# A change to a kernel

A Trainium2 kernel in Tile for eight cores. Each change is traced through the code before it is run; then its result is given, and at the end why.

## The inputs

From the reference program:

~~~python
D_MODEL = 2048
BATCH = 1
SEQ = 512
DEPTH = 2
N_REC = (DEPTH + 1) // 2
N_ATT = DEPTH // 2
RG_WIDTH = 2048
RG_HEADS = 8
RG_BLOCK = RG_WIDTH // RG_HEADS
CONV_WIDTH = 4
RG_C = 8.0
HG_HEADS = 16
HG_DK = 128
HG_DV = 128
HG_QK = HG_HEADS * HG_DK
HG_WIDTH = HG_HEADS * HG_DV
HG_CHUNK = 64
REC_IN = 2 * RG_WIDTH + 2 * HG_QK + 2 * HG_WIDTH
REC_OUT = RG_WIDTH + HG_WIDTH
REC_SPLITS = (RG_WIDTH, 2 * RG_WIDTH, 2 * RG_WIDTH + HG_QK,
              2 * RG_WIDTH + 2 * HG_QK, 2 * RG_WIDTH + 2 * HG_QK + HG_WIDTH)
ATT_HEADS = 8
ATT_DH = 128
ATT_QK = ATT_HEADS * 2 * ATT_DH
ATT_WIDTH = ATT_HEADS * 2 * ATT_DH
ATT_IN = 2 * ATT_QK + 2 * ATT_WIDTH
ATT_SPLITS = (ATT_QK, 2 * ATT_QK, 2 * ATT_QK + ATT_WIDTH)
ATT_BLOCK = 128
ROPE_DIM = ATT_DH // 4
ROPE_THETA = 500000.0
NORM_EPS = 1e-6
SUBLN_EPS = 1e-5
kernel_name = 'hybrid_rglru_hgrn2_diffattn'
_drawn_inputs = setup_float32
def setup_float32(seed: int = 0) -> dict:
    key = jax.random.key(0)
    ks = jax.random.split(key, 24)
    f32 = jnp.float32
    def nrm(k, shape, scale):
        return jax.random.normal(k, shape, f32) * scale
    u = jax.random.uniform(ks[10], (N_REC, RG_WIDTH), f32, 0.9, 0.999)
    a0 = u ** (1.0 / RG_C)
    rg_lambda = jnp.log(a0) - jnp.log1p(-a0)
    return {
        'x': nrm(ks[0], (BATCH, SEQ, D_MODEL), 1.0),
        'rec_norm': 1.0 + nrm(ks[1], (N_REC, D_MODEL), 0.01),
        'rec_w_in': nrm(ks[2], (N_REC, D_MODEL, REC_IN), D_MODEL ** -0.5),
        'rg_conv_w': nrm(ks[3], (N_REC, CONV_WIDTH, RG_WIDTH), CONV_WIDTH ** -0.5),
        'rg_conv_b': nrm(ks[4], (N_REC, RG_WIDTH), 0.01),
        'rg_w_gate_a': nrm(ks[5], (N_REC, RG_HEADS, RG_BLOCK, RG_BLOCK), RG_BLOCK ** -0.5),
        'rg_b_gate_a': nrm(ks[6], (N_REC, RG_WIDTH), 0.01),
        'rg_w_gate_x': nrm(ks[7], (N_REC, RG_HEADS, RG_BLOCK, RG_BLOCK), RG_BLOCK ** -0.5),
        'rg_b_gate_x': nrm(ks[8], (N_REC, RG_WIDTH), 0.01),
        'rg_lambda': rg_lambda,
        'hg_lb': nrm(ks[11], (N_REC, HG_QK), 0.5),
        'hg_out_norm': 1.0 + nrm(ks[12], (N_REC, HG_DV), 0.01),
        'rec_w_out': nrm(ks[13], (N_REC, REC_OUT, D_MODEL), REC_OUT ** -0.5),
        'att_norm': 1.0 + nrm(ks[14], (N_ATT, D_MODEL), 0.01),
        'att_w_in': nrm(ks[15], (N_ATT, D_MODEL, ATT_IN), D_MODEL ** -0.5),
        'att_q_norm': 1.0 + nrm(ks[16], (N_ATT, ATT_DH), 0.01),
        'att_k_norm': 1.0 + nrm(ks[17], (N_ATT, ATT_DH), 0.01),
        'att_lambda': nrm(ks[18], (N_ATT, 4, ATT_DH), 0.1),
        'att_sub_norm': 1.0 + nrm(ks[19], (N_ATT, 2 * ATT_DH), 0.01),
        'att_w_out': nrm(ks[20], (N_ATT, ATT_WIDTH, D_MODEL), ATT_WIDTH ** -0.5),
    }
def setup_float32(seed=0):
    import zlib
    import numpy as np
    out = dict(_drawn_inputs(seed))
    spreads = {}
    factors = {'rec_norm': 7.506,
     'rg_b_gate_a': 8.0,
     'rg_b_gate_x': 8.0,
     'hg_out_norm': 8.0,
     'att_norm': 8.0,
     'att_q_norm': 8.0,
     'att_k_norm': 8.0,
     'att_lambda': 2.699,
     'att_sub_norm': 8.0}
    for name, (base, spread) in spreads.items():
        noise = np.random.default_rng([zlib.crc32(name.encode()), seed]).standard_normal(out[name].shape)
        drawn = base * np.exp(spread * noise) if base else spread * noise
        out[name] = __import__('jax').numpy.asarray(drawn.astype(out[name].dtype))
    for name, factor in factors.items():
        out[name] = (out[name] * factor).astype(out[name].dtype)
    return out
def setup_inputs():
    return {k: jnp.asarray(v).astype(jnp.bfloat16) for k, v in setup_float32(0).items()}
~~~

## The kernel

This version passes the check below. Parts that the changes do not touch are left out, as marked.

~~~python
import math
import numpy as np
import concourse.bass as bass
from concourse import mybir
AF = mybir.ActivationFunctionType
OP = mybir.AluOpType
AX = mybir.AxisListType
BF = mybir.dt.bfloat16
F16 = mybir.dt.float16
F32 = mybir.dt.float32
U8 = mybir.dt.uint8
T = 512
D = 2048
GROUPS = [list(range(8))]
LAM_INIT = 0.8 - 0.6 * math.exp(-0.3)
HSCALE = 1.0 / 16.0
def input_shard_spec():
    ax = ("core_a", "core_b", "hbm")
    return {
        "rg_conv_w": (None, None, ax),
        "rg_conv_b": (None, ax),
        "rg_w_gate_a": (None, ax, None, None),
# ... lines 23 to 30 left out
def _level_masks():
# ... lines 32 to 39 left out
    for i, m in enumerate(ms):
        out[:, i, :, :] = np.tile(m.astype(np.uint8), (4, 1))[:, None, :]
    return out.reshape(128, 6 * 256)
def _rope_tables():
    half = 16
# ... lines 45 to 52 left out
def kernel(tc, ins, outs):
# ... lines 54 to 56 left out
    V, S, G, PE, SY = nc.vector, nc.scalar, nc.gpsimd, nc.tensor, nc.sync
    out = outs[0]
    x = ins["x"]
    ET = mybir.EngineType
# ... lines 61 to 67 left out
    pid = SY.partition_id()
    with contextlib.ExitStack() as es:
        cst = es.enter_context(tc.tile_pool(name="cst", bufs=1))
        wp = es.enter_context(tc.tile_pool(name="wp", bufs=1))
        psA = es.enter_context(tc.tile_pool(name="psA", bufs=4, space=bass.MemoryType.PSUM))
        psB = es.enter_context(tc.tile_pool(name="psB", bufs=4, space=bass.MemoryType.PSUM))
        l0 = es.enter_context(contextlib.ExitStack())
        w0 = l0.enter_context(tc.tile_pool(name="w0", bufs=1))
        def mm_ps():
            return psA.tile([128, 512], F32, name="mm", tag="mm")
        def aux_ps(dt=F32, n=512):
            return psB.tile([128, n], dt, name="aux", tag="aux")
        ident = cst.tile([128, 128], BF, name="ident")
        prow = cst.tile([48, 128], BF, name="prow")
        lamrow = cst.tile([2, 128], BF, name="lamrow")
        xt = [w0.tile([128, D], BF, name="xt", tag="s4", bufs=9) for _ in range(4)]
        w_in = ins["rec_w_in"]
        gw = {}
        def wload(name, gi, halves=1):
            w_t = wp.tile([128, 16, 256], BF, name=f"w_{name}", tag="w8", bufs=6)
            v = w_in[0, :, bass.ds(pid * 256 + gi * 2048, 256)].rearrange("(k p) c -> p k c", p=128)
            n = 16 // halves
            for i in range(halves):
                SY.dma_start(out=w_t[:, i * n:(i + 1) * n, :], in_=v[:, i * n:(i + 1) * n, :])
            gw[name] = w_t
        S.dma_start(out=ident[:], in_=c_eye[:, :])
        S.dma_start(out=prow[0:16, :], in_=ins["rec_norm"][0, :].rearrange("(k p) -> k p", p=128))
        S.dma_start(out=lamrow[:], in_=ins["rg_lambda"][0, :].rearrange("(m p) -> m p", p=128))
        for j in range(4):
            SY.dma_start(out=xt[j][:], in_=x[0, j * 128:(j + 1) * 128, :])
        wload("f", 3, halves=2)
        def vec_rows(r0, ap, n):
            SY.dma_start(out=prow[r0:r0 + n, :], in_=ap)
        vec_rows(16, ins["rg_conv_w"][0, :, :].rearrange("t (m p) -> (t m) p", p=128), 8)
        vec_rows(24, ins["rg_conv_b"][0, :].rearrange("(m p) -> m p", p=128), 2)
        vec_rows(26, ins["rg_b_gate_a"][0, :].rearrange("(m p) -> m p", p=128), 2)
        vec_rows(28, ins["rg_b_gate_x"][0, :].rearrange("(m p) -> m p", p=128), 2)
        vec_rows(30, ins["hg_out_norm"][0:1, :], 1)
        vec_rows(31, ins["att_norm"][0, :].rearrange("(m p) -> m p", p=128), 2)
        NR = 33
        wload("q", 2)
        lvlm = cst.tile([128, 6, 256], U8, name="lvlm")
        SY.dma_start(out=lvlm[:], in_=c_lvl[:, :].rearrange("p (a b) -> p a b", a=6))
        wload("x", 0)
        wga = cst.tile([128, 2, 256], BF, name="wga")
        wgx = cst.tile([128, 2, 256], BF, name="wgx")
        SY.dma_start(out=wga[:], in_=ins["rg_w_gate_a"][0, 0, :, :].rearrange("(k p) c -> p k c", p=128))
        SY.dma_start(out=wgx[:], in_=ins["rg_w_gate_x"][0, 0, :, :].rearrange("(k p) c -> p k c", p=128))
        wload("hg", 5)
        wload("rg", 1)
        wload("v", 4)
        xown = cst.tile([128, 4, 256], BF, name="xown")
        SY.dma_start(out=xown[:], in_=x[0, :, bass.ds(pid * 256, 256)].rearrange("(j p) c -> p j c", p=128))
        wo = wp.tile([128, 32, 256], BF, name="wo")
        SY.dma_start(out=wo[:, 0:16, :], in_=ins["rec_w_out"][0, 0:2048, :].rearrange("(k p) c -> p k c", p=128))
        SY.dma_start(out=wo[:, 16:32, :], in_=ins["rec_w_out"][0, 2048:4096, :].rearrange("(k p) c -> p k c", p=128))
        maskb_t = cst.tile([128, 128], BF, name="maskb_t")
        SY.dma_start(out=maskb_t[:], in_=c_maskb[:, :])
        rope = cst.tile([128, 4, 2, 32], F32, name="rope")
        SY.dma_start(out=rope[:], in_=c_rope[:, :].rearrange("p (a b c) -> p a b c", a=4, b=2))
        gqk = cst.tile([128, 2, 128], BF, name="gqk")
        for i, nm in enumerate(("att_q_norm", "att_k_norm")):
            SY.dma_start(out=gqk[:, i, :], in_=ins[nm][0, :].partition_broadcast(128))
        gsub = cst.tile([128, 256], BF, name="gsub")
        SY.dma_start(out=gsub[:], in_=ins["att_sub_norm"][0, :].partition_broadcast(128))
        alam = cst.tile([128, 4, 128], BF, name="alam")
        SY.dma_start(out=alam[:], in_=ins["att_lambda"][0, :, :].rearrange("a b -> (a b)").partition_broadcast(128).rearrange("p (a b) -> p a b", a=4))
        awo = wp.tile([128, 16, 256], BF, name="awo")
        SY.dma_start(out=awo[:], in_=ins["att_w_out"][0, :, :].rearrange("(k p) c -> p k c", p=128))
        w_at = ins["att_w_in"]
        ones_bf = cst.tile([128, 128], BF, name="ones_bf")
        V.memset(ones_bf[:], 1.0)
        wz = cst.tile([128, 512], BF, name="wz")
        V.memset(wz[:], 0.0)
        nhalf = cst.tile([128, 4], F32, name="nhalf")
        G.memset(nhalf[:], -0.5)
        def const_col(v, name):
            t_ = cst.tile([128, 1], F32, name=name)
            V.memset(t_[:], v)
            return t_
# ... lines 148 to 151 left out
        for _ in range(12):
            wps = mm_ps()
            PE.matmul(wps[:], lhsT=wz[:, 0:128], rhs=wz[:], start=True, stop=True)
        splr = cst.tile([2, 128], BF, name="splr")
        S.activation(splr[:], lamrow[:], AF.Softplus, scale=-1.0)
        p_ps = aux_ps(BF, 128)
        PE.transpose(p_ps[:, 0:16], prow[0:16, :], ident[0:16, 0:16])
        PE.transpose(p_ps[:, 16:18], splr[:], ident[0:2, 0:2])
        grec = cst.tile([128, 16], F32, name="grec")
        V.tensor_copy(grec[:], p_ps[:, 0:16])
        sp4 = cst.tile([128, 2], F32, name="sp4")
        V.tensor_scalar(sp4[:], p_ps[:, 16:18], 4.0, None, OP.mult)
        sp4n = cst.tile([128, 2], F32, name="sp4n")
        V.tensor_scalar(sp4n[:], p_ps[:, 16:18], -4.0, None, OP.mult)
        hTq = [wp.tile([128, 8, 512], F16, name=f"hT{i}", tag="h8", bufs=2) for i in range(2)]
        hT = [hTq[k // 8][:, k % 8, :] for k in range(16)]
        ss = cst.tile([128, 4, 2], F32, name="ss")
        rstd = cst.tile([128, 4], F32, name="rstd")
        sq1 = w0.tile([128, 1024], BF, name="sq1")
        sq2 = w0.tile([128, 1024], BF, name="sq2")
        diags = []
        for j in range(4):
            S.activation(sq1[:], xt[j][:, 0:1024], AF.Square, accum_out=ss[:, j, 0:1])
            V.scalar_tensor_tensor(sq2[:], xt[j][:, 1024:2048], 1.0, xt[j][:, 1024:2048], OP.mult, OP.mult, accum_out=ss[:, j, 1:2])
            ms = cst.tile([128, 1], F32, name=f"ms{j}")
            V.tensor_tensor(ms[:], ss[:, j, 0:1], ss[:, j, 1:2], OP.add)
            V.tensor_scalar(ms[:], ms[:], 1.0 / D, 1e-6, OP.mult, OP.add)
            G.tensor_tensor(rstd[:, j:j + 1], ms[:], nhalf[:, 0:1], OP.pow)
            dg = cst.tile([128, 128], F16, name=f"dg{j}")
            V.tensor_scalar(dg[:], ident[:], rstd[:, j:j + 1], None, OP.mult)
            diags.append(dg)
        Sall = w0.tile([128, 2, 2688], F16, name="Sall")
        G.memset(Sall[:], 0.0)
        for hf in range(2):
            for kb in range(8):
                tp = aux_ps()
                for q in range(2):
                    k = kb * 2 + q
                    for jj in range(2):
                        j = hf * 2 + jj
                        PE.matmul(tp[:, q * 256 + jj * 128:q * 256 + jj * 128 + 128], lhsT=xt[j][:, k * 128:(k + 1) * 128], rhs=diags[j][:], start=True, stop=True)
                for q in range(2):
                    k = kb * 2 + q
                    dst = hT[k][:, hf * 256:hf * 256 + 256]
                    if q == 0:
                        V.tensor_scalar(dst, tp[:, 0:256], grec[:, k:k + 1], None, OP.mult)
                    else:
                        S.activation(dst, tp[:, 256:512], AF.Copy, scale=grec[:, k:k + 1])
        def proj_cm(name, m, mid=None):
            ps = mm_ps()
            for k in range(16):
                if k == 8 and mid is not None:
                    mid()
                PE.matmul(ps[:], lhsT=gw[name][:, k, m * 128:(m + 1) * 128], rhs=hT[k][:], start=(k == 0), stop=(k == 15))
            return ps
        def big(name, dt=F32):
            return w0.tile([128, 1024], dt, name=name, tag="s4", bufs=9)
        def half(m):
            return slice(m * 512, (m + 1) * 512)
        Tt = big("Tt")
        KG = big("KG")
        for m in range(2):
            ps = proj_cm("f", m)
            S.activation(KG[:, half(m)], ps[:], AF.Sigmoid, scale=-1.0)
            S.activation(Tt[:, half(m)], ps[:], AF.Sigmoid)
        p_ps2 = aux_ps(BF, 128)
        PE.transpose(p_ps2[:, 0:NR], prow[0:NR, :], ident[0:NR, 0:NR])
        pc = cst.tile([128, NR], F32, name="pc")
        V.tensor_copy(pc[:], p_ps2[:, 0:NR])
        cw = lambda tap, m: pc[:, 16 + tap * 2 + m:17 + tap * 2 + m]
        cb = lambda m: pc[:, 24 + m:25 + m]
        hb = cst.tile([128, 4], F32, name="hb")
        V.tensor_scalar(hb[:], pc[:, 26:30], 0.5, None, OP.mult)
        gatt = cst.tile([128, 2], F32, name="gatt")
        V.tensor_scalar(gatt[:], pc[:, 31:33], HSCALE, None, OP.mult)
        qs = big("qs")
        QF = big("QF")
        qb = w0.tile([128, 1024], BF, name="qb", tag="mx", bufs=3)
        kb_ = w0.tile([128, 1024], BF, name="kb_", tag="mx", bufs=3)
        for m in range(2):
            ps = proj_cm("q", m)
            S.activation(qs[:, half(m)], ps[:], AF.Silu)
            V.tensor_tensor(QF[:, half(m)], qs[:, half(m)], Tt[:, half(m)], OP.mult)
            V.tensor_copy(kb_[:, half(m)], KG[:, half(m)])
            V.tensor_copy(qb[:, half(m)], qs[:, half(m)])
        acc = w0.tile([128, 256], F16, name="acc")
        Sv = Sall[:, :, 0:2560].rearrange("p h (i c) -> p h i c", c=640)
        Sv1 = Sall[:, :, 128:2688].rearrange("p h (i c) -> p h i c", c=1280)
        def small_level(idx, kt, qt):
# ... lines 241 to 250 left out
        def level_prep(h):
            n = 1024 // (2 * h)
            mx = w0.tile([128, 1024], BF, name="mxl", tag="mx", bufs=3)
# ... lines 254 to 258 left out
            if h < 256:
# ... lines 260 to 263 left out
                Tn = w0.tile([128, 512], F32, name="Tn", tag="Tn", bufs=2)
# ... lines 265 to 298 left out
        pend = []
        hs = [1, 2, 4, 8, 16, 32, 64, 128, 256]
        def level_step():
            if pend:
                level_mm(*pend.pop())
            if hs:
                h = hs.pop(0)
                pend.append((h, level_prep(h)))
        xc = [w0.tile([128, 512], F16, name=f"xc{m}") for m in range(2)]
        def conv(m, ps):
            cacc = w0.tile([128, 512], F32, name="cacc", tag="cacc", bufs=2)
            V.tensor_scalar(cacc[:], ps[:], cw(3, m), cb(m), OP.mult, OP.add)
            for sft in (1, 2):
                V.scalar_tensor_tensor(cacc[:, sft:], ps[:, 0:512 - sft], cw(3 - sft, m), cacc[:, sft:], OP.mult, OP.add)
            V.tensor_copy(xc[m][:, 0:3], cacc[:, 0:3])
            V.scalar_tensor_tensor(xc[m][:, 3:], ps[:, 0:509], cw(0, m), cacc[:, 3:], OP.mult, OP.add)
        def first_levels():
            level_step()
            small_level(0, kb_, qb)
        ps = proj_cm("x", 0, mid=first_levels)
        conv(0, ps)
        ps = proj_cm("x", 1, mid=level_step)
        conv(1, ps)
        level_step()
        sgh = [w0.tile([128, 512], F16, name=f"sgh{m}") for m in range(2)]
        for m in range(2):
            ps = proj_cm("hg", m, mid=level_step)
            S.activation(sgh[m][:], ps[:], AF.Silu)
            level_step()
        thr = big("thr")
        ix = big("ix")
        wt = big("wt")
        def gates(m):
            ps = mm_ps()
            for k in range(2):
                PE.matmul(ps[:], lhsT=wga[:, k, m * 128:(m + 1) * 128], rhs=xc[k][:], start=(k == 0), stop=(k == 1))
            S.activation(thr[:, half(m)], ps[:], AF.Tanh, scale=0.5, bias=hb[:, m:m + 1])
            ps = mm_ps()
            for k in range(2):
                PE.matmul(ps[:], lhsT=wgx[:, k, m * 128:(m + 1) * 128], rhs=xc[k][:], start=(k == 0), stop=(k == 1))
            S.activation(ix[:, half(m)], ps[:], AF.Tanh, scale=0.5, bias=hb[:, 2 + m:3 + m])
            S.activation(wt[:, half(m)], thr[:, half(m)], AF.Tanh, scale=sp4[:, m:m + 1], bias=sp4[:, m:m + 1])
            V.scalar_tensor_tensor(ix[:, half(m)], ix[:, half(m)], 1.0, xc[m][:], OP.add, OP.mult)
        gates(0)
        sgr = [w0.tile([128, 512], F16, name=f"sgr{m}") for m in range(2)]
        for m in range(2):
            ps = proj_cm("rg", m, mid=level_step)
            S.activation(sgr[m][:], ps[:], AF.Silu)
            if m == 0:
                gates(1)
            level_step()
        while pend or hs:
            level_step()
        for g in range(4):
            src = acc[32 * g:32 * g + 32, :].rearrange("p (h i c) -> p h i c", h=2, i=4)
            dst = Sv[32 * g:32 * g + 32, :, :, 32 * g:32 * g + 32]
            V.tensor_copy(dst, src)
        yall = [wp.tile([128, 8, 512], F16, name=f"yall{i}", tag="w8", bufs=6) for i in range(4)]
        class Coll:
            def __init__(self, dsts, **kw):
                self.st = contextlib.ExitStack()
                self.cc = self.st.enter_context(tc.collective(replica_groups=GROUPS, shared_outs=list(dsts), sems=len(dsts), **kw))
                self.dsts = list(dsts)
                self.i = 0
            def send(self, src, pat="R p f -> S p R f"):
                d, s = self.dsts[self.i], self.cc.sems[self.i]
                inc = self.cc.remote_dma_broadcast_einops(d, src, remote_sem=s, repeat=pat)
                self.cc.wait_inc(s, inc, acquire=[d])
                self.i += 1
            def close(self):
                self.st.close()
        YO = (2, 0, 3, 1)
        cy = Coll([yall[i][:] for i in YO])
        aw = {}
        def awload(name, gi):
            w_t = wp.tile([128, 16, 256], BF, name=f"aw_{name}", tag="w8", bufs=6)
            SY.dma_start(out=w_t[:], in_=w_at[0, :, bass.ds(pid * 256 + gi * 2048, 256)].rearrange("(k p) c -> p k c", p=128))
            aw[name] = w_t
        awload("q", 0)
        S.preload_act_table_set("natural_log_exp_and_others")
        ya = [w0.tile([128, 512], F16, name=f"ya{m}") for m in range(2)]
        yb = [w0.tile([128, 512], F16, name=f"yb{m}") for m in range(2)]
        def recur(m):
            l1 = w0.tile([128, 512], F32, name="l1", tag="rgt", bufs=4)
            l2 = w0.tile([128, 512], F32, name="l2", tag="rgt", bufs=4)
            a_ = w0.tile([128, 512], F32, name="a_", tag="rgt", bufs=4)
            h_ = w0.tile([128, 512], F32, name="h_", tag="rgt", bufs=4)
            S.activation(l1[:], wt[:, half(m)], AF.Ln, scale=0.5, bias=c_tiny[:])
            S.activation(l2[:], wt[:, half(m)], AF.Ln, scale=1.0, bias=c_one[:])
            V.tensor_tensor(l1[:], l1[:], l2[:], OP.subtract)
            S.activation(a_[:], thr[:, half(m)], AF.Exp, scale=sp4n[:, m:m + 1], bias=sp4n[:, m:m + 1])
            S.activation(l1[:], l1[:], AF.Exp, scale=0.5)
            V.tensor_tensor(l1[:], l1[:], ix[:, half(m)], OP.mult)
            V.tensor_tensor_scan(h_[:], a_[:], l1[:], 0.0, OP.mult, OP.add)
            V.tensor_tensor(ya[m][:], h_[:], sgr[m][:], OP.mult)
            cy.send(ya[m][:])
        vt = w0.tile([128, 2, 512], F16, name="vt")
        def vproj(hd):
            ps = mm_ps()
            for j in range(4):
                for k in range(16):
                    PE.matmul(ps[:, j * 128:j * 128 + 128], lhsT=hT[k][:, j * 128:(j + 1) * 128], rhs=gw["v"][:, k, hd * 128:(hd + 1) * 128], start=(k == 0), stop=(k == 15))
            S.activation(vt[:, hd, :], ps[:], AF.Copy)
        ops = [None, None]
        def av(hd):
            o_ps = mm_ps()
            for i in range(4):
                PE.matmul(o_ps[:, i * 128:512], lhsT=vt[:, hd, i * 128:(i + 1) * 128], rhs=Sall[:, hd, i * 640:i * 512 + 512], start=(i == 0), stop=(i == 3))
            ops[hd] = o_ps
        def hgout(hd):
            o_ps = ops[hd]
            osq = w0.tile([128, 512], BF, name="osq", tag="osq", bufs=2)
            S.activation(osq[:], o_ps[:], AF.Square)
            ssp = aux_ps()
            PE.matmul(ssp[:], lhsT=ones_bf[:], rhs=osq[:], start=True, stop=True)
            rs = w0.tile([128, 512], F32, name="hrs", tag="hrs", bufs=2)
            S.activation(rs[:], ssp[:], AF.Ln, scale=1.0 / 128, bias=c_hgeps[:])
            S.activation(rs[:], rs[:], AF.Exp, scale=-0.5)
            V.tensor_tensor(rs[:], rs[:], sgh[hd][:], OP.mult)
            V.scalar_tensor_tensor(yb[hd][:], o_ps[:], pc[:, 30:31], rs[:], OP.mult, OP.mult)
            cy.send(yb[hd][:])
        recur(0)
        vproj(0)
        av(0)
        hgout(0)
        recur(1)
        vproj(1)
        awload("k", 1)
        av(1)
        hgout(1)
        xp = [mm_ps() for _ in range(2)]
        for m in range(2):
            for j in range(4):
                PE.matmul(xp[m][:, j * 128:(j + 1) * 128], lhsT=xown[:, j, m * 128:(m + 1) * 128], rhs=ident[:], start=(j == 0), stop=False, skip_group_check=True)
        def oproj(pi, m, stop=False):
            for r in range(8):
                k = (16 if pi < 2 else 0) + 2 * r + (pi % 2)
                PE.matmul(xp[m][:], lhsT=wo[:, k, m * 128:(m + 1) * 128], rhs=yall[pi][:, r, :], start=False, stop=(stop and r == 7), skip_group_check=True)
        h1u = [cst.tile([128, 512], F16, name=f"h1u{m}") for m in range(2)]
        x1f = [cst.tile([128, 512], F32, name=f"x1f{m}") for m in range(2)]
        x1q = [cst.tile([128, 512], BF, name=f"x1q{m}") for m in range(2)]
        ssp1 = aux_ps()
        ssl = cst.tile([1, 512], F32, name="ssl")
        h1a = [wp.tile([128, 8, 512], F16, name=f"h1a{i}", tag="h8", bufs=2) for i in range(2)]
        ss8 = cst.tile([8, 512], F32, name="ss8")
        def x1_post(m):
            S.activation(h1u[m][:], xp[m][:], AF.Copy, scale=gatt[:, m:m + 1])
            ch.send(h1u[m][:])
            V.tensor_copy(x1f[m][:], xp[m][:])
            S.activation(x1q[m][:], xp[m][:], AF.Square)
        oproj(YO[0], 0)
        oproj(YO[0], 1)
        oproj(YO[1], 0)
        oproj(YO[1], 1)
        oproj(YO[2], 0)
        oproj(YO[3], 0, stop=True)
        cy.close()
        ch = Coll([h1a[0][:], h1a[1][:], ss8[:]])
        x1_post(0)
        oproj(YO[2], 1)
        oproj(YO[3], 1, stop=True)
        x1_post(1)
        for m in range(2):
            PE.matmul(ssp1[0:1, :], lhsT=ones_bf[:, 0:1], rhs=x1q[m][:], start=(m == 0), stop=(m == 1))
        S.activation(ssl[:], ssp1[0:1, :], AF.Copy)
        ch.send(ssl[:], "R p f -> S (R p) f")
        ch.close()
        l0.close()
        w1 = es.enter_context(tc.tile_pool(name="w1", bufs=1))
        awload("v", 2)
        awload("g", 3)
        x1tok = w1.tile([128, 4, 256], F32, name="x1tok")
        identf = w1.tile([128, 128], F32, name="identf")
        V.tensor_copy(identf[:], ident[:])
        for jp in range(2):
            ps = aux_ps()
            for jj in range(2):
                for m in range(2):
                    j = jp * 2 + jj
                    PE.transpose(ps[:, jj * 256 + m * 128:jj * 256 + m * 128 + 128], x1f[m][:, j * 128:(j + 1) * 128], identf[:])
            S.activation(x1tok[:, jp * 2:jp * 2 + 2, :], ps[:].rearrange("p (a b) -> p a b", a=2), AF.Copy)
        nlam = w1.tile([128, 1], F32, name="nlam")
        lprod = w1.tile([128, 2, 128], F32, name="lprod")
        lsum = w1.tile([128, 2], F32, name="lsum")
# ... lines 483 to 488 left out
        gsl = w1.tile([128, 256], F32, name="gsl")
        V.tensor_scalar(gsl[:], gsub[:], 1.0 - LAM_INIT, None, OP.mult)
        ones8 = w1.tile([8, 1], F32, name="ones8")
        V.memset(ones8[:], 1.0)
        qk_ps = [mm_ps() for _ in range(4)]
        def qkproj(i, j):
            for r in range(8):
                k = 2 * r + i
                lh = h1a[i][:, r, j * 128:(j + 1) * 128]
                first, last = (i == 0 and r == 0), (i == 1 and r == 7)
                PE.matmul(qk_ps[j][:, 0:256], lhsT=lh, rhs=aw["q"][:, k, :], start=first, stop=last, skip_group_check=True)
                PE.matmul(qk_ps[j][:, 256:512], lhsT=lh, rhs=aw["k"][:, k, :], start=False, stop=last, skip_group_check=True)
        ms1 = w1.tile([128, 4], F32, name="ms1")
        epsq = w1.tile([128, 4], F32, name="epsq")
        rs16 = w1.tile([128, 4], F32, name="rs16")
        hrs = w1.tile([128, 4], F32, name="hrs1")
        def stats():
            st_ps = aux_ps(F32, 4)
            for j in range(4):
                PE.matmul(st_ps[:, j:j + 1], lhsT=ss8[:, j * 128:(j + 1) * 128], rhs=ones8[:], start=True, stop=True)
            V.tensor_scalar(ms1[:], st_ps[:, 0:4], 1.0 / D, 1e-6, OP.mult, OP.add)
            V.tensor_scalar(epsq[:], ms1[:], 1e-6 * HSCALE * HSCALE, None, OP.mult)
            S.activation(rs16[:], ms1[:], AF.Ln)
            S.activation(rs16[:], rs16[:], AF.Exp, scale=-0.5)
            V.tensor_scalar(rs16[:], rs16[:], 1.0 / HSCALE, None, OP.mult)
            V.tensor_scalar(hrs[:], rs16[:], 0.5, None, OP.mult)
        qkT = w1.tile([128, 4, 512], F16, name="qkT")
# ... lines 516 to 518 left out
        def qk_norm(j):
            sqv = w1.tile([128, 512], F32, name="sqv", tag="sqv", bufs=2)
            S.activation(sqv[:], qk_ps[j][:], AF.Square)
            r4 = w1.tile([128, 4], F32, name="r4", tag="r4", bufs=2)
            V.reduce_sum(r4[:], sqv[:].rearrange("p (a b) -> p a b", a=4), axis=AX.X)
            V.tensor_scalar(r4[:], r4[:], 1.0 / 128, epsq[:, j:j + 1], OP.mult, OP.add)
            S.activation(r4[:], r4[:], AF.Ln)
            S.activation(r4[:], r4[:], AF.Exp, scale=-0.5)
            qn = w1.tile([128, 4, 128], F16, name="qn", tag="qn", bufs=2)
            for i in range(4):
                V.scalar_tensor_tensor(qn[:, i, :], qk_ps[j][:, i * 128:(i + 1) * 128], r4[:, i:i + 1], gqk[:, i // 2, :], OP.mult, OP.mult)
            rA = w1.tile([128, 4, 32], F32, name="rA", tag="rA", bufs=2)
            rB = w1.tile([128, 4, 32], F32, name="rB", tag="rB", bufs=2)
            ccb = rope[:, j, 0:1, :].to_broadcast([128, 4, 32])
            V.tensor_tensor(rA[:], qn[:, :, 0:32], ccb, OP.mult)
            V.tensor_tensor(rB[:, :, 0:16], qn[:, :, 16:32], rope[:, j, 1:2, 0:16].to_broadcast([128, 4, 16]), OP.mult)
            V.tensor_tensor(rB[:, :, 16:32], qn[:, :, 0:16], rope[:, j, 1:2, 16:32].to_broadcast([128, 4, 16]), OP.mult)
            V.tensor_tensor(qn[:, :, 0:32], rA[:], rB[:], OP.add)
            qnt[j] = qn
        def qk_T(j):
            tp = aux_ps(F16, 512)
            for i in range(4):
                PE.transpose(tp[:, i * 128:(i + 1) * 128], qnt[j][:, i, :], identh[:])
            S.activation(qkT[:, :, j * 128:(j + 1) * 128], tp[:].rearrange("p (a b) -> p a b", a=4), AF.Copy)
        identh = w1.tile([128, 128], F16, name="identh")
        V.tensor_copy(identh[:], ident[:])
        att = {}
        def scores(j):
            n = (j + 1) * 128
            pr, lr = [], []
            for i in range(2):
                sc = aux_ps()
                PE.matmul(sc[:, 0:n], lhsT=qkT[:, i, j * 128:(j + 1) * 128], rhs=qkT[:, 2 + i, 0:n], start=True, stop=False)
                PE.matmul(sc[:, j * 128:n], lhsT=ident[:], rhs=maskb_t[:], start=False, stop=True)
                nm = w1.tile([128, 1], F32, name="nm", tag="nm", bufs=4)
                V.reduce_max(nm[:], sc[:, 0:n], axis=AX.X)
                V.tensor_scalar(nm[:], nm[:], -qscale, None, OP.mult)
                p_ = w1.tile([128, 512], F16, name="p_", tag="p_", bufs=4)
                l_ = w1.tile([128, 1], F32, name="l_", tag="l_", bufs=4)
                S.activation(p_[:, 0:n], sc[:, 0:n], AF.Exp, scale=qscale, bias=nm[:], accum_out=l_[:])
                V.reciprocal(l_[:], l_[:])
                pr.append(p_)
                lr.append(l_)
            V.tensor_tensor(lr[1][:], lr[1][:], nlam[:], OP.mult)
            V.tensor_scalar(pr[0][:, 0:n], pr[0][:, 0:n], lr[0][:], None, OP.mult)
            at = w1.tile([128, 512], F16, name="at", tag="at", bufs=2)
            V.scalar_tensor_tensor(at[:, 0:n], pr[1][:, 0:n], lr[1][:], pr[0][:, 0:n], OP.mult, OP.add)
            att[j] = at
        def at_T(j):
            n = (j + 1) * 128
            tp = aux_ps(F16, 512)
            for kb in range(j + 1):
                PE.transpose(tp[:, kb * 128:(kb + 1) * 128], att[j][:, kb * 128:(kb + 1) * 128], identh[:])
            aT = w1.tile([128, 512], F16, name=f"aT{j}")
            S.activation(aT[:, 0:n], tp[:, 0:n], AF.Copy)
            attnT[j] = aT
        va = w1.tile([128, 4, 256], F16, name="va")
        Gt = w1.tile([128, 4, 256], F16, name="Gt")
        pvg = {}
        def hproj(name, j):
            if j % 2 == 0:
                pvg[name] = mm_ps()
            ps = pvg[name][:, (j % 2) * 256:(j % 2) * 256 + 256]
            for k2 in range(16):
                i, r = k2 // 8, k2 % 8
                PE.matmul(ps, lhsT=h1a[i][:, r, j * 128:(j + 1) * 128], rhs=aw[name][:, 2 * r + i, :], start=(k2 == 0), stop=(k2 == 15))
            return ps
        def vj(j):
            ps = hproj("v", j)
            S.activation(va[:, j, :], ps, AF.Copy, scale=rs16[:, j:j + 1])
        def gj(j):
            ps = hproj("g", j)
            gx = w1.tile([128, 256], F32, name="gx", tag="gx", bufs=2)
            th = w1.tile([128, 256], F32, name="th", tag="th", bufs=2)
            S.activation(th[:], ps, AF.Tanh, scale=hrs[:, j:j + 1])
            V.scalar_tensor_tensor(gx[:], ps, hrs[:, j:j + 1], gsl[:], OP.mult, OP.mult)
            V.scalar_tensor_tensor(Gt[:, j, :], th[:], 1.0, gx[:], OP.add, OP.mult)
        y1a = [wp.tile([128, 2, 8, 256], F16, name=f"y1a{i}", tag="w8", bufs=6) for i in range(2)]
        yy = {}
        def pv(j):
            o_ps = aux_ps(F32, 256)
            for kb in range(j + 1):
                PE.matmul(o_ps[:, 0:256], lhsT=attnT[j][:, kb * 128:(kb + 1) * 128], rhs=va[:, kb, :], start=(kb == 0), stop=(kb == j))
            osq = w1.tile([128, 256], F32, name="osq1", tag="osq1", bufs=2)
            so = w1.tile([128, 1], F32, name="so", tag="so", bufs=2)
            S.activation(osq[:], o_ps[:, 0:256], AF.Square, accum_out=so[:])
            V.tensor_scalar(so[:], so[:], 1.0 / 256, 1e-5, OP.mult, OP.add)
            ro = w1.tile([128, 1], F32, name="ro", tag="ro", bufs=2)
            G.tensor_tensor(ro[:], so[:], nhalf[:, 0:1], OP.pow)
            y_ = w1.tile([128, 256], F16, name="y_", tag="y_", bufs=2)
            V.scalar_tensor_tensor(y_[:], o_ps[:, 0:256], ro[:], Gt[:, j, :], OP.mult, OP.mult)
            yy[j] = y_
        def y_T(j):
            tp = aux_ps(F16, 256)
            for m in range(2):
                PE.transpose(tp[:, m * 128:(m + 1) * 128], yy[j][:, m * 128:(m + 1) * 128], identh[:])
            yT = w1.tile([128, 256], F16, name="yT", tag="yT", bufs=4)
            V.tensor_copy(yT[:], tp[:, 0:256])
            cf.send(yT[:])
        def final(j):
            ps = mm_ps()
            for k in range(16):
                r, m = k // 2, k % 2
                PE.matmul(ps[:, 0:256], lhsT=y1a[j // 2][:, j % 2, r, m * 128:(m + 1) * 128], rhs=awo[:, k, :], start=(k == 0), stop=(k == 15))
            fo = w1.tile([128, 256], BF, name="fo", tag="fo", bufs=4)
            V.tensor_tensor(fo[:], ps[:, 0:256], x1tok[:, j, :], OP.add)
            return fo
        for j in range(4):
            qkproj(0, j)
        stats()
        qkproj(1, 0)
        qk_norm(0)
        qkproj(1, 1)
        qk_norm(1)
        qkproj(1, 2)
        qk_T(0)
        qk_norm(2)
        scores(0)
        qkproj(1, 3)
        vj(0)
        at_T(0)
        qk_T(1)
        qk_norm(3)
        scores(1)
        vj(1)
        at_T(1)
        qk_T(2)
        scores(2)
        vj(2)
        S.preload_act_table_set("exp_and_others")
        vj(3)
        fin = [wp.tile([128, 2, 8, 256], BF, name=f"fin{i}", tag="w8", bufs=6) for i in range(2)]
        cf = Coll([y1a[j // 2][:, j % 2] for j in range(4)] + [fin[j // 2][:, j % 2] for j in range(4)])
        at_T(2)
        qk_T(3)
        gj(0)
        pv(0)
        scores(3)
        gj(1)
        y_T(0)
        pv(1)
        gj(2)
        y_T(1)
        pv(2)
        at_T(3)
        gj(3)
        y_T(2)
        pv(3)
        f0 = final(0)
        y_T(3)
        cf.send(f0[:])
        for j in range(1, 4):
            f_ = final(j)
            cf.send(f_[:])
        cf.close()
        for j in range(4):
            SY.dma_start(out=out[0, j * 128:(j + 1) * 128, :], in_=fin[j // 2][:, j % 2].rearrange("p r c -> p (r c)"))
~~~

## The check

Each version is built for the chip and then run in the instruction-level simulator with its race detector on. The run must end, and the outputs must be finite and agree with the reference within bounds. A version can fail by a data race, a semaphore race, a deadlock, NaN or inf, wrong values, a read of memory that it has not written, or a refusal by the build. The simulator fills memory that was never written with NaN and refuses most reads of bytes that still belong to an earlier tile. Tile gives a tile its slot at its first write; tiles of one tag take their slots in the order in which the code first writes them, while other ready work may be reordered; a deadlock over slots is found when the kernel is built.

## Change 1, to the kernel above

~~~diff
--- before.py
+++ after.py
@@ -92,10 +92,15 @@
             gw[name] = w_t
         S.dma_start(out=ident[:], in_=c_eye[:, :])
         S.dma_start(out=prow[0:16, :], in_=ins["rec_norm"][0, :].rearrange("(k p) -> k p", p=128))
-        S.dma_start(out=lamrow[:], in_=ins["rg_lambda"][0, :].rearrange("(m p) -> m p", p=128))
-        for j in range(4):
-            SY.dma_start(out=xt[j][:], in_=x[0, j * 128:(j + 1) * 128, :])
-        wload("f", 3, halves=2)
+        SY.dma_start(out=xt[0][:], in_=x[0, 0:128, :])
+        SY.dma_start(out=xt[1][:], in_=x[0, 128:256, :])
+        gw["f"] = wp.tile([128, 16, 256], BF, name="w_f", tag="w8", bufs=6)
+        wf_v = w_in[0, :, bass.ds(pid * 256 + 3 * 2048, 256)].rearrange("(k p) c -> p k c", p=128)
+        SY.dma_start(out=gw["f"][:, 0:8, :], in_=wf_v[:, 0:8, :])
+        SY.dma_start(out=xt[2][:], in_=x[0, 256:384, :])
+        SY.dma_start(out=xt[3][:], in_=x[0, 384:512, :])
+        SY.dma_start(out=gw["f"][:, 8:16, :], in_=wf_v[:, 8:16, :])
+        SY.dma_start(out=lamrow[:], in_=ins["rg_lambda"][0, :].rearrange("(m p) -> m p", p=128))
         def vec_rows(r0, ap, n):
             SY.dma_start(out=prow[r0:r0 + n, :], in_=ap)
         vec_rows(16, ins["rg_conv_w"][0, :, :].rearrange("t (m p) -> (t m) p", p=128), 8)
@@ -113,8 +118,8 @@
         wgx = cst.tile([128, 2, 256], BF, name="wgx")
         SY.dma_start(out=wga[:], in_=ins["rg_w_gate_a"][0, 0, :, :].rearrange("(k p) c -> p k c", p=128))
         SY.dma_start(out=wgx[:], in_=ins["rg_w_gate_x"][0, 0, :, :].rearrange("(k p) c -> p k c", p=128))
+        wload("rg", 1)
         wload("hg", 5)
-        wload("rg", 1)
         wload("v", 4)
         xown = cst.tile([128, 4, 256], BF, name="xown")
         SY.dma_start(out=xown[:], in_=x[0, :, bass.ds(pid * 256, 256)].rearrange("(j p) c -> p j c", p=128))
@@ -149,20 +154,13 @@
         c_one = const_col(1.0, "c_one")
         c_hgeps = const_col(128e-6, "c_hgeps")
         es.enter_context(tc.manual_schedule(engines={ET.PE, ET.Activation, ET.Pool}))
-        for _ in range(12):
+        for _ in range(20):
             wps = mm_ps()
             PE.matmul(wps[:], lhsT=wz[:, 0:128], rhs=wz[:], start=True, stop=True)
-        splr = cst.tile([2, 128], BF, name="splr")
-        S.activation(splr[:], lamrow[:], AF.Softplus, scale=-1.0)
         p_ps = aux_ps(BF, 128)
         PE.transpose(p_ps[:, 0:16], prow[0:16, :], ident[0:16, 0:16])
-        PE.transpose(p_ps[:, 16:18], splr[:], ident[0:2, 0:2])
         grec = cst.tile([128, 16], F32, name="grec")
         V.tensor_copy(grec[:], p_ps[:, 0:16])
-        sp4 = cst.tile([128, 2], F32, name="sp4")
-        V.tensor_scalar(sp4[:], p_ps[:, 16:18], 4.0, None, OP.mult)
-        sp4n = cst.tile([128, 2], F32, name="sp4n")
-        V.tensor_scalar(sp4n[:], p_ps[:, 16:18], -4.0, None, OP.mult)
         hTq = [wp.tile([128, 8, 512], F16, name=f"hT{i}", tag="h8", bufs=2) for i in range(2)]
         hT = [hTq[k // 8][:, k % 8, :] for k in range(16)]
         ss = cst.tile([128, 4, 2], F32, name="ss")
@@ -170,7 +168,7 @@
         sq1 = w0.tile([128, 1024], BF, name="sq1")
         sq2 = w0.tile([128, 1024], BF, name="sq2")
         diags = []
-        for j in range(4):
+        def xstat(j):
             S.activation(sq1[:], xt[j][:, 0:1024], AF.Square, accum_out=ss[:, j, 0:1])
             V.scalar_tensor_tensor(sq2[:], xt[j][:, 1024:2048], 1.0, xt[j][:, 1024:2048], OP.mult, OP.mult, accum_out=ss[:, j, 1:2])
             ms = cst.tile([128, 1], F32, name=f"ms{j}")
@@ -180,23 +178,19 @@
             dg = cst.tile([128, 128], F16, name=f"dg{j}")
             V.tensor_scalar(dg[:], ident[:], rstd[:, j:j + 1], None, OP.mult)
             diags.append(dg)
-        Sall = w0.tile([128, 2, 2688], F16, name="Sall")
-        G.memset(Sall[:], 0.0)
-        for hf in range(2):
-            for kb in range(8):
-                tp = aux_ps()
+        def xtr(hf, kb):
+            tp = aux_ps()
+            for q in range(2):
+                k = kb * 2 + q
+                for jj in range(2):
+                    j = hf * 2 + jj
+                    PE.matmul(tp[:, q * 256 + jj * 128:q * 256 + jj * 128 + 128], lhsT=xt[j][:, k * 128:(k + 1) * 128], rhs=diags[j][:], start=True, stop=True)
+            k = kb * 2
+            if kb % 2 == 0:
+                V.tensor_tensor(hTq[k // 8][:, k % 8:k % 8 + 2, hf * 256:hf * 256 + 256], tp[:].rearrange("p (q t) -> p q t", q=2), grec[:, k:k + 2].unsqueeze(2).to_broadcast([128, 2, 256]), OP.mult)
+            else:
                 for q in range(2):
-                    k = kb * 2 + q
-                    for jj in range(2):
-                        j = hf * 2 + jj
-                        PE.matmul(tp[:, q * 256 + jj * 128:q * 256 + jj * 128 + 128], lhsT=xt[j][:, k * 128:(k + 1) * 128], rhs=diags[j][:], start=True, stop=True)
-                for q in range(2):
-                    k = kb * 2 + q
-                    dst = hT[k][:, hf * 256:hf * 256 + 256]
-                    if q == 0:
-                        V.tensor_scalar(dst, tp[:, 0:256], grec[:, k:k + 1], None, OP.mult)
-                    else:
-                        S.activation(dst, tp[:, 256:512], AF.Copy, scale=grec[:, k:k + 1])
+                    S.activation(hT[k + q][:, hf * 256:hf * 256 + 256], tp[:, q * 256:q * 256 + 256], AF.Copy, scale=grec[:, k + q:k + q + 1])
         def proj_cm(name, m, mid=None):
             ps = mm_ps()
             for k in range(16):
@@ -208,12 +202,34 @@
             return w0.tile([128, 1024], dt, name=name, tag="s4", bufs=9)
         def half(m):
             return slice(m * 512, (m + 1) * 512)
+        f_ps = [mm_ps() for _ in range(2)]
+        def fproj(hf, k0, k1):
+            tsl = slice(hf * 256, hf * 256 + 256)
+            for m in range(2):
+                for k in range(k0, k1):
+                    PE.matmul(f_ps[m][:, tsl], lhsT=gw["f"][:, k, m * 128:(m + 1) * 128], rhs=hT[k][:, tsl], start=(k == 0), stop=(k == 15))
+        xstat(0)
+        xstat(1)
+        for kb in range(4):
+            xtr(0, kb)
+        xstat(2)
+        for kb in range(4, 8):
+            xtr(0, kb)
+        xstat(3)
+        Sall = w0.tile([128, 2, 2688], F16, name="Sall")
+        G.memset(Sall[:], 0.0)
+        fproj(0, 0, 8)
+        for kb in range(8):
+            xtr(1, kb)
+        fproj(0, 8, 16)
+        fproj(1, 0, 16)
         Tt = big("Tt")
         KG = big("KG")
         for m in range(2):
-            ps = proj_cm("f", m)
-            S.activation(KG[:, half(m)], ps[:], AF.Sigmoid, scale=-1.0)
-            S.activation(Tt[:, half(m)], ps[:], AF.Sigmoid)
+            S.activation(KG[:, half(m)], f_ps[m][:], AF.Sigmoid, scale=-1.0)
+            S.activation(Tt[:, half(m)], f_ps[m][:], AF.Sigmoid)
+        splr = cst.tile([2, 128], BF, name="splr")
+        S.activation(splr[:], lamrow[:], AF.Softplus, scale=-1.0)
         p_ps2 = aux_ps(BF, 128)
         PE.transpose(p_ps2[:, 0:NR], prow[0:NR, :], ident[0:NR, 0:NR])
         pc = cst.tile([128, NR], F32, name="pc")
@@ -224,12 +240,19 @@
         V.tensor_scalar(hb[:], pc[:, 26:30], 0.5, None, OP.mult)
         gatt = cst.tile([128, 2], F32, name="gatt")
         V.tensor_scalar(gatt[:], pc[:, 31:33], HSCALE, None, OP.mult)
+        sp4 = cst.tile([128, 2], F32, name="sp4")
+        sp4n = cst.tile([128, 2], F32, name="sp4n")
         qs = big("qs")
         QF = big("QF")
         qb = w0.tile([128, 1024], BF, name="qb", tag="mx", bufs=3)
         kb_ = w0.tile([128, 1024], BF, name="kb_", tag="mx", bufs=3)
         for m in range(2):
             ps = proj_cm("q", m)
+            if m == 0:
+                p_ps3 = aux_ps(BF, 128)
+                PE.transpose(p_ps3[:, 0:2], splr[:], ident[0:2, 0:2])
+                V.tensor_scalar(sp4[:], p_ps3[:, 0:2], 4.0, None, OP.mult)
+                V.tensor_scalar(sp4n[:], p_ps3[:, 0:2], -4.0, None, OP.mult)
             S.activation(qs[:, half(m)], ps[:], AF.Silu)
             V.tensor_tensor(QF[:, half(m)], qs[:, half(m)], Tt[:, half(m)], OP.mult)
             V.tensor_copy(kb_[:, half(m)], KG[:, half(m)])
@@ -320,11 +343,6 @@
         ps = proj_cm("x", 1, mid=level_step)
         conv(1, ps)
         level_step()
-        sgh = [w0.tile([128, 512], F16, name=f"sgh{m}") for m in range(2)]
-        for m in range(2):
-            ps = proj_cm("hg", m, mid=level_step)
-            S.activation(sgh[m][:], ps[:], AF.Silu)
-            level_step()
         thr = big("thr")
         ix = big("ix")
         wt = big("wt")
@@ -339,21 +357,6 @@
             S.activation(ix[:, half(m)], ps[:], AF.Tanh, scale=0.5, bias=hb[:, 2 + m:3 + m])
             S.activation(wt[:, half(m)], thr[:, half(m)], AF.Tanh, scale=sp4[:, m:m + 1], bias=sp4[:, m:m + 1])
             V.scalar_tensor_tensor(ix[:, half(m)], ix[:, half(m)], 1.0, xc[m][:], OP.add, OP.mult)
-        gates(0)
-        sgr = [w0.tile([128, 512], F16, name=f"sgr{m}") for m in range(2)]
-        for m in range(2):
-            ps = proj_cm("rg", m, mid=level_step)
-            S.activation(sgr[m][:], ps[:], AF.Silu)
-            if m == 0:
-                gates(1)
-            level_step()
-        while pend or hs:
-            level_step()
-        for g in range(4):
-            src = acc[32 * g:32 * g + 32, :].rearrange("p (h i c) -> p h i c", h=2, i=4)
-            dst = Sv[32 * g:32 * g + 32, :, :, 32 * g:32 * g + 32]
-            V.tensor_copy(dst, src)
-        yall = [wp.tile([128, 8, 512], F16, name=f"yall{i}", tag="w8", bufs=6) for i in range(4)]
         class Coll:
             def __init__(self, dsts, **kw):
                 self.st = contextlib.ExitStack()
@@ -367,15 +370,14 @@
                 self.i += 1
             def close(self):
                 self.st.close()
-        YO = (2, 0, 3, 1)
-        cy = Coll([yall[i][:] for i in YO])
+        YO = (2, 3, 0, 1)
         aw = {}
         def awload(name, gi):
             w_t = wp.tile([128, 16, 256], BF, name=f"aw_{name}", tag="w8", bufs=6)
-            SY.dma_start(out=w_t[:], in_=w_at[0, :, bass.ds(pid * 256 + gi * 2048, 256)].rearrange("(k p) c -> p k c", p=128))
+            src = w_at[0, :, bass.ds(pid * 256 + gi * 2048, 256)].rearrange("(k p) c -> p k c", p=128)
+            for i in range(4):
+                SY.dma_start(out=w_t[:, 4 * i:4 * i + 4, :], in_=src[:, 4 * i:4 * i + 4, :])
             aw[name] = w_t
-        awload("q", 0)
-        S.preload_act_table_set("natural_log_exp_and_others")
         ya = [w0.tile([128, 512], F16, name=f"ya{m}") for m in range(2)]
         yb = [w0.tile([128, 512], F16, name=f"yb{m}") for m in range(2)]
         def recur(m):
@@ -392,13 +394,49 @@
             V.tensor_tensor_scan(h_[:], a_[:], l1[:], 0.0, OP.mult, OP.add)
             V.tensor_tensor(ya[m][:], h_[:], sgr[m][:], OP.mult)
             cy.send(ya[m][:])
+        sgr = [w0.tile([128, 512], F16, name=f"sgr{m}") for m in range(2)]
+        sgh = [w0.tile([128, 512], F16, name=f"sgh{m}") for m in range(2)]
+        ps = proj_cm("rg", 0, mid=level_step)
+        S.activation(sgr[0][:], ps[:], AF.Silu)
+        level_step()
+        gates(0)
+        def mid_rg():
+            level_step()
+            gates(1)
+        ps = proj_cm("rg", 1, mid=mid_rg)
+        S.activation(sgr[1][:], ps[:], AF.Silu)
+        S.preload_act_table_set("natural_log_exp_and_others")
+        level_step()
+        yall = [wp.tile([128, 8, 512], F16, name=f"yall{i}", tag="w8", bufs=6) for i in range(4)]
+        cy = Coll([yall[i][:] for i in YO])
+        def mid_hg():
+            level_step()
+            recur(0)
+        hps0 = proj_cm("hg", 0, mid=mid_hg)
+        level_step()
+        recur(1)
+        hps1 = proj_cm("hg", 1, mid=level_step)
+        S.activation(sgh[0][:], hps0[:], AF.Silu)
+        S.activation(sgh[1][:], hps1[:], AF.Silu)
+        S.preload_act_table_set("natural_log_exp_and_others")
+        while pend or hs:
+            level_step()
+        for g in range(4):
+            src = acc[32 * g:32 * g + 32, :].rearrange("p (h i c) -> p h i c", h=2, i=4)
+            dst = Sv[32 * g:32 * g + 32, :, :, 32 * g:32 * g + 32]
+            V.tensor_copy(dst, src)
+        awload("q", 0)
         vt = w0.tile([128, 2, 512], F16, name="vt")
-        def vproj(hd):
-            ps = mm_ps()
-            for j in range(4):
+        vps = {}
+        def vproj(hd, j0, j1):
+            if hd not in vps:
+                vps[hd] = mm_ps()
+            ps = vps[hd]
+            for j in range(j0, j1):
                 for k in range(16):
                     PE.matmul(ps[:, j * 128:j * 128 + 128], lhsT=hT[k][:, j * 128:(j + 1) * 128], rhs=gw["v"][:, k, hd * 128:(hd + 1) * 128], start=(k == 0), stop=(k == 15))
-            S.activation(vt[:, hd, :], ps[:], AF.Copy)
+            if j1 == 4:
+                V.tensor_copy(vt[:, hd, :], ps[:])
         ops = [None, None]
         def av(hd):
             o_ps = mm_ps()
@@ -417,15 +455,13 @@
             V.tensor_tensor(rs[:], rs[:], sgh[hd][:], OP.mult)
             V.scalar_tensor_tensor(yb[hd][:], o_ps[:], pc[:, 30:31], rs[:], OP.mult, OP.mult)
             cy.send(yb[hd][:])
-        recur(0)
-        vproj(0)
+        vproj(0, 0, 4)
+        vproj(1, 0, 1)
         av(0)
+        vproj(1, 1, 3)
         hgout(0)
-        recur(1)
-        vproj(1)
+        vproj(1, 3, 4)
         awload("k", 1)
-        av(1)
-        hgout(1)
         xp = [mm_ps() for _ in range(2)]
         for m in range(2):
             for j in range(4):
@@ -446,23 +482,20 @@
             ch.send(h1u[m][:])
             V.tensor_copy(x1f[m][:], xp[m][:])
             S.activation(x1q[m][:], xp[m][:], AF.Square)
+        av(1)
         oproj(YO[0], 0)
+        hgout(1)
+        oproj(YO[1], 0)
         oproj(YO[0], 1)
-        oproj(YO[1], 0)
-        oproj(YO[1], 1)
         oproj(YO[2], 0)
         oproj(YO[3], 0, stop=True)
         cy.close()
         ch = Coll([h1a[0][:], h1a[1][:], ss8[:]])
         x1_post(0)
+        oproj(YO[1], 1)
         oproj(YO[2], 1)
         oproj(YO[3], 1, stop=True)
         x1_post(1)
-        for m in range(2):
-            PE.matmul(ssp1[0:1, :], lhsT=ones_bf[:, 0:1], rhs=x1q[m][:], start=(m == 0), stop=(m == 1))
-        S.activation(ssl[:], ssp1[0:1, :], AF.Copy)
-        ch.send(ssl[:], "R p f -> S (R p) f")
-        ch.close()
         l0.close()
         w1 = es.enter_context(tc.tile_pool(name="w1", bufs=1))
         awload("v", 2)
@@ -470,13 +503,12 @@
         x1tok = w1.tile([128, 4, 256], F32, name="x1tok")
         identf = w1.tile([128, 128], F32, name="identf")
         V.tensor_copy(identf[:], ident[:])
-        for jp in range(2):
+        def tok_T(m):
             ps = aux_ps()
-            for jj in range(2):
-                for m in range(2):
-                    j = jp * 2 + jj
-                    PE.transpose(ps[:, jj * 256 + m * 128:jj * 256 + m * 128 + 128], x1f[m][:, j * 128:(j + 1) * 128], identf[:])
-            S.activation(x1tok[:, jp * 2:jp * 2 + 2, :], ps[:].rearrange("p (a b) -> p a b", a=2), AF.Copy)
+            for j in range(4):
+                PE.transpose(ps[:, j * 128:j * 128 + 128], x1f[m][:, j * 128:(j + 1) * 128], identf[:])
+            S.activation(x1tok[:, :, m * 128:(m + 1) * 128], ps[:].rearrange("p (a b) -> p a b", a=4), AF.Copy)
+        tok_T(0)
         nlam = w1.tile([128, 1], F32, name="nlam")
         lprod = w1.tile([128, 2, 128], F32, name="lprod")
         lsum = w1.tile([128, 2], F32, name="lsum")
@@ -490,8 +522,10 @@
         V.tensor_scalar(gsl[:], gsub[:], 1.0 - LAM_INIT, None, OP.mult)
         ones8 = w1.tile([8, 1], F32, name="ones8")
         V.memset(ones8[:], 1.0)
-        qk_ps = [mm_ps() for _ in range(4)]
+        qk_ps = {}
         def qkproj(i, j):
+            if i == 0:
+                qk_ps[j] = mm_ps()
             for r in range(8):
                 k = 2 * r + i
                 lh = h1a[i][:, r, j * 128:(j + 1) * 128]
@@ -576,9 +610,7 @@
         Gt = w1.tile([128, 4, 256], F16, name="Gt")
         pvg = {}
         def hproj(name, j):
-            if j % 2 == 0:
-                pvg[name] = mm_ps()
-            ps = pvg[name][:, (j % 2) * 256:(j % 2) * 256 + 256]
+            ps = mm_ps()[:, 0:256]
             for k2 in range(16):
                 i, r = k2 // 8, k2 % 8
                 PE.matmul(ps, lhsT=h1a[i][:, r, j * 128:(j + 1) * 128], rhs=aw[name][:, 2 * r + i, :], start=(k2 == 0), stop=(k2 == 15))
@@ -623,38 +655,46 @@
             fo = w1.tile([128, 256], BF, name="fo", tag="fo", bufs=4)
             V.tensor_tensor(fo[:], ps[:, 0:256], x1tok[:, j, :], OP.add)
             return fo
-        for j in range(4):
-            qkproj(0, j)
+        qkproj(0, 0)
+        for m in range(2):
+            PE.matmul(ssp1[0:1, :], lhsT=ones_bf[:, 0:1], rhs=x1q[m][:], start=(m == 0), stop=(m == 1))
+        S.activation(ssl[:], ssp1[0:1, :], AF.Copy)
+        ch.send(ssl[:], "R p f -> S (R p) f")
+        ch.close()
+        tok_T(1)
+        qkproj(0, 1)
+        qkproj(0, 2)
+        qkproj(1, 0)
         stats()
-        qkproj(1, 0)
         qk_norm(0)
         qkproj(1, 1)
         qk_norm(1)
         qkproj(1, 2)
         qk_T(0)
         qk_norm(2)
+        qkproj(0, 3)
         scores(0)
         qkproj(1, 3)
+        qk_T(1)
+        qk_norm(3)
         vj(0)
         at_T(0)
-        qk_T(1)
-        qk_norm(3)
         scores(1)
         vj(1)
+        qk_T(2)
+        vj(2)
         at_T(1)
-        qk_T(2)
         scores(2)
-        vj(2)
+        vj(3)
+        qk_T(3)
+        pv(0)
+        gj(0)
         S.preload_act_table_set("exp_and_others")
-        vj(3)
+        scores(3)
+        at_T(2)
+        gj(1)
         fin = [wp.tile([128, 2, 8, 256], BF, name=f"fin{i}", tag="w8", bufs=6) for i in range(2)]
         cf = Coll([y1a[j // 2][:, j % 2] for j in range(4)] + [fin[j // 2][:, j % 2] for j in range(4)])
-        at_T(2)
-        qk_T(3)
-        gj(0)
-        pv(0)
-        scores(3)
-        gj(1)
         y_T(0)
         pv(1)
         gj(2)
@@ -664,12 +704,12 @@
         gj(3)
         y_T(2)
         pv(3)
-        f0 = final(0)
+        fo = [final(0), None, None, None]
         y_T(3)
-        cf.send(f0[:])
+        cf.send(fo[0][:])
         for j in range(1, 4):
-            f_ = final(j)
-            cf.send(f_[:])
+            fo[j] = final(j)
+            cf.send(fo[j][:])
         cf.close()
         for j in range(4):
             SY.dma_start(out=out[0, j * 128:(j + 1) * 128, :], in_=fin[j // 2][:, j % 2].rearrange("p r c -> p (r c)"))
~~~

### Trace

1. Hunks in the diff's order.
 - Loads: `lamrow` moves to the SY queue; `xt` and `gw["f"]` are interleaved; `wload("rg", 1)` goes before `hg` (tag `w8`).
 - Warm-up goes from 12 to 20 matmuls; `splr`, `sp4`, `sp4n` move later.
 - `xstat(j)` and `xtr(hf, kb)` become functions; even `kb` evacuates `tp` with one broadcast `V.tensor_tensor`.
 - `f_ps` holds two `mm` banks, filled by `fproj` in token halves.
 - `p_ps3` (tag `aux`) carries the transposed `splr`.
 - The `rg` projections and `gates` precede `hg`; `recur` is called around `hg`; `YO` becomes `(2, 3, 0, 1)`; `awload` uses four DMAs.
 - `vproj(hd, j0, j1)` is split; `av`, `hgout` and `oproj` are reordered.
 - The `ssp1` sum and `ch.close()` move after `qkproj(0, 0)`; `tok_T(m)` transposes per `m`.
 - `qk_ps` becomes a dict; `hproj` takes a bank per call.
 - The attention calls are reordered; `fo` becomes a list.

2. Loads. `gw["f"]` has shape [128,16,256]; slices 0:8 and 8:16 cover all of it. `xt[0]`..`xt[3]` cover rows 0 to 511. `lamrow` is read by `splr` after the load in program order, so Tile adds the wait. Nothing is left unwritten.

3. `xstat`/`xtr`. Is `diags[j]` present at each use? `xstat(0)` and `xstat(1)` append entries 0 and 1; `xtr(0, kb)` uses j = 0, 1. `xstat(2)` and `xstat(3)` come before `xtr(1, 0)`, which uses j = 2, 3. For kb=0, output `hTq[0][:, 0:2, 0:256]`, input [128,2,256] from PSUM, and `grec[:, 0:2]` broadcast to the same shape. For kb=6, k=12, giving `hTq[1][:, 4:6, ...]`. One PSUM input and one SBUF input is legal on Vector. Odd kb=7 writes hT[14] and hT[15]. All 16 blocks are written.

4. `f_ps`. Does the second half's start destroy the first half? The Trainium skill's PSUM page says the first matmul's flag clears bits over the whole 2 KiB bank, not data. `fproj(0, 0, 8)` and `fproj(0, 8, 16)` accumulate columns 0:256; `fproj(1, 0, 16)` starts columns 256:512 after `stop=(k == 15)` of the first half. Between the two parts of the first half only `xtr(1, kb)` runs, in `aux` banks. m=0 and m=1 have separate banks. The sum stands.

5. `sp4`. Its source `p_ps3[:, 0:2]` is written by the transpose of `splr`, after the Softplus activation. Its first reader is `gates(0)`, later in the code. This closes.

6. Slots of `w8`, 6 buffers. First writes: f, q, x, rg, hg, v. Then the four `yall` tiles need the slots of f, q, x, rg. All projections of those four precede `cy = Coll(...)`. Then `aw_q` follows hg, whose last reader is `hps1`, printed before `awload("q", 0)`; `aw_k` follows v, whose last reader `vproj(1, 3, 4)` is printed before `awload("k", 1)`. The changed rg/hg order matches the changed use order, so no cycle shows here.

7. Send order against `YO`. Sends: `recur(0)`, `recur(1)`, `hgout(0)`, `hgout(1)`, to `yall` 2, 3, 0, 1. `oproj` takes rows from 0 for pi of 2 or 3 (RG), and from 16 for pi of 0 or 1 (HG). ya goes to 2 and 3, yb to 0 and 1. Each block meets its weights. `sgr[0]` and `sgr[1]` are written before `recur`; `sgh` before `hgout`. `level_prep` and `level_mm` are partly left out, so their PSUM use is not judged.

8. `vproj(1, 0, 1)`, `(1, 1, 3)`, `(1, 3, 4)` cover j = 0, then 1 and 2, then 3, in one bank from `vps[1]`. Completed column ranges keep their data across a later start. The copy at `j1 == 4` precedes `av(1)`. For `av(0)`, `vproj(0, 0, 4)` fills vt[:, 0]. In order.

9. `oproj` on `xp`: m=0 gets YO[0], YO[1], YO[2], YO[3]; m=1 gets YO[0], then YO[1], YO[2], YO[3]. Each is counted once, stop last.

10. `ssp1` and `ch`. `qkproj(0, 0)` reads `h1a[0]`, delivered by the first send in `x1_post(0)`. The `ssl` send is third, to `ss8`, and `stats()` follows `ch.close()`. `x1q` and `ssl` live in `cst`, which outlasts `l0.close()`. `tok_T(1)` fills columns 128:256 of `x1tok` before `final`.

11. `qk_ps`: banks are taken in order j = 0, 1, 2, 3, each with `first` at i=0, r=0 before its i=1 pass. `qkproj(0, 3)` comes before `qkproj(1, 3)`. `stats()` comes before `qk_norm(0)`, so `epsq` is written. The `hproj` banks follow `qk_norm` releases.

12. Attention order. New calls: `vj(3)`, `qk_T(3)`, `pv(0)`, `gj(0)`, preload, `scores(3)`, `at_T(2)`, `gj(1)`, later `y_T(0)`, `pv(1)`, `gj(2)`. What does `pv(0)` read? `attnT[0]` from `at_T(0)`: written. `va[:, 0, :]` from `vj(0)`: written. Then `V.scalar_tensor_tensor(y_[:], o_ps[:, 0:256], ro[:], Gt[:, j, :], OP.mult, OP.mult)` reads `Gt[:, 0, :]`.

13. Who writes `Gt[:, 0, :]`? Only `V.scalar_tensor_tensor(Gt[:, j, :], th[:], 1.0, gx[:], OP.add, OP.mult)` in `gj(j)`, and `gj(0)` is now the call after `pv(0)`. The tile `Gt = w1.tile([128, 4, 256], F16, name="Gt")` has no memset, and the lines left out before `qk_norm` precede its creation, so they cannot write it.

14. Can scheduling put the write first? Tile derives dependencies from the traced order: a read followed by a write is write-after-read, so `gj(0)`'s write is held behind `pv(0)`'s read. Vector is not in `manual_schedule`, but a reorder may not cross that dependency. The read therefore precedes the first write on every schedule, and `Gt` has not even received its slot by a write.

15. Other trips: `pv(1)` follows `gj(1)`, `pv(2)` follows `gj(2)`, `pv(3)` follows `gj(3)`. Only j = 0 is inverted. `y_T(0)` would then carry those bytes to all cores.

16. Weighing: the one certain fault is the read of `Gt[:, 0, :]` before any write; everything else checked closes on printed lines. The expected first failure is a read of never-written or stale memory, ahead of any NaN seen in the output. A build-time refusal of the slotless read is the lesser alternative. The forecast is a failure as an unwritten read.

Verdict before the run: it reads memory that it has not written, or goes out of bounds (chance of passing: 3 in 100).

### Result

The version read memory that it had not written, or went out of bounds.

~~~text
concourse.bass_interp.WorkerFailure: Worker process crashed during simulation: 1 (exit code 1), 2 (exit code 1), 3 (exit code 1), 4 (exit code 1), 5 (exit code 1), 6 (exit code 1), 7 (exit code 1), 8 (exit code 1)
Worker 1 raised RuntimeError: Attempt to read data for sbuf tensor Gt_1318 (id: 142) accessed memory that's potentially conflicting with
- QF_455 (line 202, id: 61)
(The other workers' errors are in this exception's `raised`, and on stderr.)
~~~

## Trying a fix

Step 13 found it. `Gt_1318` is the unwritten `Gt` read by `pv(0)`, and `QF_455` is the earlier `w0` tile whose bytes it reached. The repair must put `gj(0)` before `pv(0)`; the other three pairs already stand in that order.

~~~diff
--- before.py
+++ after.py
@@ -688,6 +688,6 @@
         vj(3)
         qk_T(3)
+        gj(0)
         pv(0)
-        gj(0)
         S.preload_act_table_set("exp_and_others")
         scores(3)
~~~

`gj(0)` needs only `h1a`, `aw["g"]`, `hrs` and `gsl`, all written earlier, so `Gt[:, 0, :]` is filled before its read. The swap adds no tile: `gj(0)` takes an `mm` bank and `pv(0)` an `aux` bank, both after releases that do not depend on them. The remaining consumers follow their producers. A race or wrong value hidden behind the first stop is the main risk, and looks small. Chance of passing: 90 in 100.

The patched version passed the check.

The run confirms that the swap cures the fault: the patched version passes, though it was not run on a chip. It restores the order of these two calls that stood before the change, which the read of `Gt[:, 0, :]` needs. Given up is the new placing of `pv(0)` ahead of `gj(0)`, with its one matmul ahead of the other's sixteen; the rest of the change stays. No single hunk was tested alone.

## Why change 1 failed

The deciding rule, a refusal to read bytes still belonging to an earlier tile, is stated with the check. Before the change `gj(0)` stood above `pv(0)`, so Tile made the read wait for the write.

A chip would be harmed (not run): by the code alone, `y_` for the first 128 tokens would be a product with leftover bytes, and `y_T(0)` would send the result to all cores.

The trace in hindsight. The forecast was right, by the right cause: steps 12 to 14 decided it, and they hold.

Step 13 names only the lines left out before `qk_norm`; the other omitted lines also stand before `Gt` is created, so its conclusion holds for them too.

The pass of the patched version shows that the other reorderings, taken together, meet the check.

To carry over. When calls to helper functions are reordered, list for each moved call the tiles it reads and writes, and confirm that the helper whose write a reader needs, here `gj(j)` for `Gt[:, j, :]`, is still called before that reader.
